# A change to a kernel

A Trainium2 kernel in Tile. Each change is traced through the code before it is run; then its result is given, and at the end why.

## The inputs

From the reference program:

~~~python
D_MODEL = 1024
BATCH = 1
SEQ = 1024
DEPTH = 1
N_RET_HEADS = 4
RET_QK_DIM = 128
RET_V_DIM = 2 * RET_QK_DIM
RET_QK_W = N_RET_HEADS * RET_QK_DIM
RET_V_W = N_RET_HEADS * RET_V_DIM
CHUNK = 128
ROPE_BASE = 10000.0
POOL_WINDOWS = (2, 4, 8, 16)
POOL_GROUPS = len(POOL_WINDOWS)
POOL_GROUP_DIM = 128
POOL_W = POOL_GROUPS * POOL_GROUP_DIM
D_FF = 4 * D_MODEL
IN_COLS = 2 * RET_QK_W + 2 * RET_V_W + POOL_W + 2 * D_MODEL
EPS = 1e-6
kernel_name = "hybrid_retention_pool_gated_block"
_drawn_inputs = setup_inputs
def setup_inputs(seed: int = 0) -> dict:
    key = jax.random.key(seed)
    ks = jax.random.split(key, 16)
    L = DEPTH
    f32 = jnp.float32
    def nrm(k, shape, fan_in):
        return jax.random.normal(k, shape, f32) * (fan_in ** -0.5)
    def gain(k, shape):
        return 1.0 + 0.02 * jax.random.normal(k, shape, f32)
    return {
        "x": jax.random.normal(ks[0], (BATCH, SEQ, D_MODEL), f32),
        "ln_mix": gain(ks[1], (L, D_MODEL)),
        "w_in": nrm(ks[2], (L, D_MODEL, IN_COLS), D_MODEL),
        "b_gate": 0.02 * jax.random.normal(ks[3], (L, 2 * D_MODEL), f32),
        "gn_gain": gain(ks[4], (L, RET_V_W)),
        "w_ret_up": nrm(ks[5], (L, RET_V_W, D_MODEL), RET_V_W),
        "pool_w": nrm(ks[6], (L, POOL_GROUPS, POOL_GROUP_DIM, POOL_GROUP_DIM), POOL_GROUP_DIM),
        "pool_scale": gain(ks[7], (L, POOL_W)),
        "w_pool_up": nrm(ks[8], (L, POOL_W, D_MODEL), POOL_W),
        "w_o": nrm(ks[9], (L, D_MODEL, D_MODEL), D_MODEL),
        "ln_mlp": gain(ks[10], (L, D_MODEL)),
        "w_up": nrm(ks[11], (L, D_MODEL, D_FF), D_MODEL),
        "w_down": nrm(ks[12], (L, D_FF, D_MODEL), D_FF),
        "ln_final": gain(ks[13], (D_MODEL,)),
    }
def setup_inputs(seed=0):
    import zlib
    import numpy as np
    out = dict(_drawn_inputs(seed))
    spreads = {}
    factors = {'ln_mix': 3.295,
     'b_gate': 8.0,
     'gn_gain': 30.74,
     'pool_scale': 23.947,
     'ln_mlp': 12.996,
     'ln_final': 7.477}
    for name, (base, spread) in spreads.items():
        noise = np.random.default_rng([zlib.crc32(name.encode()), seed]).standard_normal(out[name].shape)
        drawn = base * np.exp(spread * noise) if base else spread * noise
        out[name] = __import__('jax').numpy.asarray(drawn.astype(out[name].dtype))
    for name, factor in factors.items():
        out[name] = (out[name] * factor).astype(out[name].dtype)
    return out
~~~

## The kernel

This version passes the check below. Parts that the changes do not touch are left out, as marked.

~~~python
from contextlib import ExitStack
import numpy as np
import concourse.bass as bass
import concourse.tile as tile
from concourse import mybir
from concourse._compat import with_exitstack
from concourse.masks import make_identity
F32 = mybir.dt.float32
F32R = mybir.dt.float32r
AF = mybir.ActivationFunctionType
ALU = mybir.AluOpType
PSUM = bass.MemoryType.PSUM
P = 128
D = 1024
S = 1024
KT = D // P
TT = S // P
HALF = 512
NH = 4
DK = 128
DV = 256
CH = 128
WINDOWS = (2, 4, 8, 16)
DFF = 4096
NF = DFF // P
NJ = NF // 2
NLAST = 4
BUILD = ((0,), (1, 2), (3,), ())
POOLED = 3
RET = (5, 6, 7, 8)
EPS = 1e-6
GAMMA = [1.0 - 2.0 ** (-5.0 - h) for h in range(NH)]
V_LNM, V_GNG, V_BG, V_PSC, V_LNL, V_LNF, V_N = 0, 8, 16, 32, 36, 44, 52
@with_exitstack
def block_kernel(ctx: ExitStack, tc: tile.TileContext, a: dict, out: bass.AP):
    nc = tc.nc
    ctx.enter_context(nc.allow_low_precision("float32 operands are carried as exact pairs"))
    consts = ctx.enter_context(tc.tile_pool(name="consts", bufs=1))
    apool = ctx.enter_context(tc.tile_pool(name="apool", bufs=1))
    wpool = ctx.enter_context(tc.tile_pool(name="wpool", bufs=4))
    rpool = ctx.enter_context(tc.tile_pool(name="rpool", bufs=2))
    stat = ctx.enter_context(tc.tile_pool(name="stat", bufs=2))
    pmm = ctx.enter_context(tc.tile_pool(name="pmm", bufs=5, space=PSUM))
    paux = ctx.enter_context(tc.tile_pool(name="paux", bufs=3, space=PSUM))
    nc.scalar.preload_act_table_set("sigmoid_and_others")
    idle = apool.tile([P, HALF], mybir.dt.bfloat16, tag="a", name="idle", bufs=9)
    nc.vector.memset(idle, 0.0)
    awake = pmm.tile([P, HALF], F32, tag="mm", name="awake")
    for i in range(12):
        nc.tensor.matmul(awake, idle[:, :P], idle, start=True, stop=True)
    ident = consts.tile([P, P], F32, name="ident")
    make_identity(nc, ident)
    ones = consts.tile([P, 2], F32, name="ones")
    nc.gpsimd.memset(ones, 1.0)
    nhalf = consts.tile([P, 4], F32, name="nhalf")
    nc.gpsimd.memset(nhalf, -0.5)
    vec = consts.tile([P, V_N], F32, name="vec")
    decays = consts.tile([P, 3, NH], F32, name="decays")
    mask = consts.tile([P, NH, CH], F32, name="mask")
    corr = consts.tile([P, 4, 16], F32, name="corr")
    BUFS = {"h": 16, "r": 16, "a": 9}
    def a_tile(tag, name, dtype=F32, shape=(P, S)):
        return apool.tile(list(shape), dtype, tag=tag, name=name, bufs=BUFS[tag])
    def pair_tile(tag, name):
        return a_tile(tag, name, F32R, (P, 2, HALF))
    def mm_bank(name):
        return pmm.tile([P, HALF], F32, tag="mm", name=name)
    def aux_bank(name):
        return paux.tile([P, HALF], F32, tag="aux", name=name)
    def w_tile(name, dtype=F32R):
        return wpool.tile([P, 2 * S], dtype, tag="w", name=name)
    def load_raw(src, name):
        raw = rpool.tile([P, S], F32, tag="raw", name=f"raw_{name}")
        nc.sync.dma_start(raw, src)
        return raw
    def split_weights(raw, hi, lo, on_vector=False):
        if on_vector:
            nc.vector.tensor_copy(hi, raw)
        else:
            nc.scalar.activation(hi, raw, AF.Copy)
        nc.vector.tensor_tensor(lo, raw, hi.bitcast(F32), ALU.subtract)
    def load_split(src, hi, lo, name):
        split_weights(load_raw(src, name), hi, lo)
    def load_piece(src, name, cols=P, raw=None, on_vector=False):
        w = w_tile(name)
        raw = raw if raw is not None else load_raw(src, name)
        split_weights(raw, w[:, :S], w[:, S:], on_vector)
        return w.rearrange("p (s k j) -> p s k j", s=2, j=cols)
    def load_wide(src, name, raws=None):
        whi, wlo = w_tile(name + "_hi"), w_tile(name + "_lo")
        for i in range(2):
            sl = slice(i * S, (i + 1) * S)
            raw = raws[i] if raws else load_raw(src[i], f"{name}_{i}")
            split_weights(raw, whi[:, sl], wlo[:, sl])
        return [w.rearrange("p (k j) -> p k j", j=256) for w in (whi, wlo)]
    PASSES = ((0, 0), (0, 1), (1, 0))
    def product(ps, nk, stationary, moving):
        n = nk * len(PASSES)
        i = 0
        for k in range(nk):
            for sa, sb in PASSES:
                nc.tensor.matmul(
                    ps, stationary(k, sa), moving(k, sb), start=i == 0, stop=i == n - 1
                )
                i += 1
    def feature_major(ps, w, x, half, nk=KT, j0=0):
        product(
            ps, nk,
            lambda k, s: w[:, s, k, j0 : j0 + P],
            lambda k, s: x[k][half][:, s, :],
        )
    def split_pair(dst, src):
        nc.scalar.activation(dst[:, 0, :], src, AF.Copy)
        nc.vector.tensor_tensor(dst[:, 1, :], src, dst[:, 0, :].bitcast(F32), ALU.subtract)
    def split_scaled(dst, ps, scale):
        nc.scalar.activation(dst[:, 0, :], ps, AF.Copy, scale=scale)
        nc.vector.scalar_tensor_tensor(
            dst[:, 1, :], ps, scale, dst[:, 0, :].bitcast(F32), ALU.mult, ALU.subtract
        )
    def rstd_of(ssq, name, n):
        tag = f"rstd_{name}" if name[0] == "a" else "rstd"
        rstd = stat.tile([P, n], F32, tag=tag, name=f"rstd_{name}")
        if name[0] == "z":
            nc.scalar.activation(rstd, ssq, AF.Copy, scale=1.0 / D, bias=EPS)
        else:
            nc.vector.tensor_scalar(rstd, ssq, 1.0 / D, EPS, ALU.mult, ALU.add)
        nc.gpsimd.tensor_tensor(rstd, rstd, nhalf[:, :n], ALU.pow)
        return rstd
    def spread(rstd, n, name):
        ps = aux_bank(f"spread_{name}")
        for t in range(n):
            nc.tensor.transpose(
                ps[:, t * P : (t + 1) * P], rstd[:, t : t + 1].to_broadcast([P, P]), ident
            )
        return ps[:, : n * P]
    def token_rstd(sums, name):
        n = sums[0].shape[1] // P
        ps = aux_bank(f"sums_{name}")
        for t in range(n):
            for i, part in enumerate(sums):
                nc.tensor.matmul(
                    ps[:, t : t + 1], part[:, t * P : (t + 1) * P], ones[:, :1],
                    start=i == 0, stop=i == len(sums) - 1,
                )
        return spread(rstd_of(ps[:, :n], name, n), n, name)
    dram = ctx.enter_context(tc.tile_pool(name="dram", bufs=1, space=bass.MemoryType.DRAM))
    def dram_tile(name, shape):
        return dram.tile(list(shape), F32, name=name)
    def pair_dram(name, n):
        return dram_tile(name, (n, P, 2, HALF))
    def store_pair(dst, t):
        nc.gpsimd.dma_start(dst, t.bitcast(F32))
    def load_pair(t, src):
        nc.sync.dma_start(t.bitcast(F32), src)
    B11, B21, B22, T1, T2, T3, T4 = range(7)
    def seven(name, src, moving, done, late=False, after=None):
        raw = w_tile(f"raw_{name}", F32)
        nc.sync.dma_start(raw, src)
        raw = raw.rearrange("p (b j) -> p b j", b=4)
        a11, a12, a22, a21 = (raw[:, i, :] for i in range(4))
        tmp = w_tile(f"tmp_{name}", F32).rearrange("p (b j) -> p b j", b=4)
        p1, u2, u4, s3 = (tmp[:, i, :] for i in range(4))
        s1, s2, s4 = a21, a11, a12
        ws = {}
        def stationary(x, src, *adds):
            for dst, u, v in adds:
                nc.vector.tensor_tensor(dst, u, v, ALU.add)
            ws[x] = pair_tile("a", f"w{x}_{name}")
            split_pair(ws[x], src)
        def mult(ps, x, ks=range(4), start=True):
            for k in ks:
                for n, (sa, sb) in enumerate(PASSES):
                    nc.tensor.matmul(
                        ps, ws[x][:, sa, k * P : (k + 1) * P], moving[x][k][:, sb, :],
                        start=start and k == 0 and n == 0, stop=k == 3 and n == 2,
                        skip_group_check=not start,
                    )
        X, Y = mm_bank(f"ps_X{name}"), aux_bank(f"ps_Y{name}")
        Z, V = mm_bank(f"ps_Z{name}"), mm_bank(f"ps_V{name}")
        groups = {
            B11: (X, (a11,)),
            T2: (Y, (s2, (s3, a11, a21), (s1, a21, a22), (s2, s1, a11))),
            T1: (Z, (s1,)),
            T3: (V, (s3,)),
        }
        rest = range(4)
        if late:
            rest = (3,)
            for x, (ps, made) in groups.items():
                stationary(x, *made)
                mult(ps, x, range(3))
        def opening(x):
            ps, made = groups[x]
            if not late:
                stationary(x, *made)
            mult(ps, x, rest)
        def closing(ps, x, *made):
            stationary(x, *made)
            mult(ps, x, start=False)
        opening(B11)
        nc.scalar.activation(p1, X, AF.Copy)
        opening(T2)
        nc.vector.tensor_tensor(u2, p1, Y, ALU.subtract)
        closing(X, B21, a12)
        done(0, 0, X)
        if after:
            after()
        opening(T1)
        nc.vector.tensor_tensor(u4, u2, Z, ALU.add)
        opening(T3)
        done(1, 1, V, u4)
        closing(Z, B22, s4, (s4, a12, s2))
        done(0, 1, Z, u2)
        closing(V, T4, a22)
        done(1, 0, V, u2)
    def moving_blocks(lo, hi, given=True):
        l0, l1 = lo[:, :HALF], lo[:, HALF:]
        h0, h1 = hi[:, :HALF], hi[:, HALF:]
        if given:
            yield B11, l0
        nc.vector.tensor_tensor(l0, l0, l1, ALU.subtract)
        yield T1, l0
        nc.vector.tensor_tensor(l1, h1, l1, ALU.subtract)
        yield T3, l1
        if given:
            yield B22, h1
        nc.vector.tensor_tensor(h1, h1, l0, ALU.add)
        yield T2, h1
        if given:
            yield B21, h0
        nc.vector.tensor_tensor(h0, h1, h0, ALU.subtract)
        yield T4, h0
    xT = a["xT"].rearrange("(k p) t -> p k t", p=P)
    hT = [[None, None] for _ in range(KT)]
    nc.scalar.dma_start(vec, a["vec"])
    raw_q = rpool.tile([P, S], F32, tag="raw", name="raw_w_qT0")
    xt = [[None] * (KT // 2) for _ in range(2)]
    def load_xT(half, pairs=range(KT // 2)):
        for kp in pairs:
            xt[half][kp] = a_tile("r", f"xT{half}_{kp}", shape=(P, 2, HALF))
            nc.sync.dma_start(
                xt[half][kp], xT[:, 2 * kp : 2 * kp + 2, half * HALF : (half + 1) * HALF]
            )
    xs = []
    def load_x(half):
        for t in range(4 * half, 4 * half + 4):
            xs.append(a_tile("r", f"x_{t}"))
            nc.sync.dma_start(xs[t], a["x"][t * P : (t + 1) * P, :])
    xt[0][0] = a_tile("r", "xT0_0", shape=(P, 2, HALF))
    nc.sync.dma_start(raw_q[:, :HALF], a["w_fm"][0][:, :HALF])
    nc.scalar.dma_start(xt[0][0][:, 0, :], xT[:, 0, :HALF])
    nc.sync.dma_start(xt[0][0][:, 1, :], xT[:, 1, :HALF])
    load_xT(0, (1,))
    nc.sync.dma_start(raw_q[:, HALF:], a["w_fm"][0][:, HALF:])
    raw_k = load_raw(a["w_fm"][4], "w_kT0")
    load_xT(0, (2, 3))
    load_xT(1)
    R1 = a_tile("a", "R1")
    load_x(0)
    cosT, sinT = a_tile("r", "cosT"), a_tile("r", "sinT")
    nc.sync.dma_start(cosT, a["cosT"])
    nc.sync.dma_start(sinT, a["sinT"])
    raw_q1 = load_raw(a["w_fm"][1], "w_qT1")
    load_x(1)
    raw_v = [load_raw(a["w_v"][0][0], "w_v0_0")]
    raw_v.append(load_raw(a["w_v"][0][1], "w_v0_1"))
    for t, name in ((mask, "mask"), (decays, "decays"), (corr, "corr")):
        nc.sync.dma_start(t, a[name])
    def gained_half(half, ks=range(KT)):
        for k in ks:
            hT[k][half] = pair_tile("h", f"hT{k}_{half}")
            split_scaled(
                hT[k][half], xt[half][k // 2][:, k % 2, :], vec[:, V_LNM + k : V_LNM + k + 1]
            )
    w_q = w_tile("w_qT0").rearrange("p (s n) -> p s n", s=2)
    for sl in (slice(0, HALF), slice(HALF, S)):
        split_weights(raw_q[:, sl], w_q[:, 0, sl], w_q[:, 1, sl], on_vector=True)
        if sl.start == 0:
            gained_half(0, range(4))
    w_first = {"qT0": w_q.rearrange("p s (k j) -> p s k j", j=P)}
    w_first["kT0"] = load_piece(None, "w_kT0", raw=raw_k)
    gained_half(0, range(4, KT))
    gained_half(1)
    w_first["qT1"] = load_piece(None, "w_qT1", raw=raw_q1)
    rstd1 = []
    for half in range(2):
        sl = slice(half * HALF, (half + 1) * HALF)
        ssq = stat.tile([P, 4], F32, tag="ssq", name=f"ssq_a{half}")
        for t in range(4):
            xh = xs[half * 4 + t]
            nc.scalar.activation(xh, xh, AF.Square, accum_out=ssq[:, t : t + 1])
        rstd1.append(rstd_of(ssq, f"a{half}", 4))
        nc.vector.tensor_copy(R1[:, sl], spread(rstd1[half], 4, f"a{half}"))
        nc.vector.tensor_tensor(cosT[:, sl], cosT[:, sl], R1[:, sl], ALU.mult)
        nc.vector.tensor_tensor(sinT[:, sl], sinT[:, sl], R1[:, sl], ALU.mult)
    def rotary(*wanted):
        ws, dsts = {}, {}
        for col, name in wanted:
            w = w_first.pop(name, None)
            ws[name] = w if w is not None else load_piece(a["w_fm"][col], f"w_{name}")
            dsts[name] = a_tile("r", name)
        order = [(name, half) for half in range(2) for _, name in wanted]
        for name, half in order:
            dst = dsts[name]
            sl = slice(half * HALF, (half + 1) * HALF)
            ps = mm_bank(f"ps_{name}_{half}")
            feature_major(ps, ws[name], hT, half)
            tmp = a_tile("r", f"rot_{name}_{half}", shape=(P, HALF))
            nc.vector.tensor_tensor(dst[:, sl], ps, cosT[:, sl], ALU.mult)
            nc.vector.tensor_tensor(tmp[64:, :], ps[:64, :], sinT[:64, sl], ALU.mult)
            nc.vector.tensor_tensor(tmp[:64, :], ps[64:, :], sinT[64:, sl], ALU.mult)
            nc.vector.tensor_tensor(dst[:, sl], dst[:, sl], tmp, ALU.add)
        return [dsts[name] for _, name in wanted]
    def values(h):
        w = load_wide(a["w_v"][h], f"w_v{h}", raw_v if h == 0 else None)
        v = []
        for pr in range(TT // 2):
            vt = a_tile("r", f"v{h}_{pr}", F32R, (P, 2, 2, DV))
            ps = mm_bank(f"ps_v{h}_{pr}")
            half = pr // 2
            for i in range(2):
                c0 = (pr % 2 * 2 + i) * P
                product(
                    ps[:, i * DV : (i + 1) * DV], KT,
                    lambda k, s: hT[k][half][:, s, c0 : c0 + P],
                    lambda k, s: w[s][:, k, :],
                )
            for i in range(2):
                t = pr % 2 * 2 + i
                split_scaled(
                    vt[:, :, i, :], ps[:, i * DV : (i + 1) * DV], rstd1[half][:, t : t + 1]
                )
            v.append(vt)
        return v
    def exact(ps, lhs, rhs, start=True, stop=True):
        for n, (sa, sb) in enumerate(PASSES):
            nc.tensor.matmul(
                ps, lhs(sa), rhs(sb), start=start and n == 0, stop=stop and n == len(PASSES) - 1
            )
    retn_dram = dram_tile("retn_dram", (KT, P, S))
    def retain(h, qT, kT, v):
        kz, scm = [], []
        for half in range(2):
            ps = aux_bank(f"ps_kt{h}_{half}")
            for t in range(4):
                c = half * 4 + t
                nc.tensor.transpose(
                    ps[:, t * CH : (t + 1) * CH], kT[:, c * CH : (c + 1) * CH], ident
                )
            kz.append(pair_tile("r", f"kz{h}_{half}"))
            split_scaled(kz[half], ps, decays[:, 0, h : h + 1])
            ps = aux_bank(f"ps_s{h}_{half}")
            for t in range(4):
                c = half * 4 + t
                sl = slice(c * CH, (c + 1) * CH)
                nc.tensor.matmul(
                    ps[:, t * CH : (t + 1) * CH], kT[:, sl], qT[:, sl], start=True, stop=True
                )
            pc = ps.rearrange("p (c i) -> p c i", i=CH)
            nc.vector.tensor_tensor(
                pc, pc, mask[:, h : h + 1, :].to_broadcast([P, 4, CH]), ALU.mult
            )
            scm.append(pair_tile("r", f"scm{h}_{half}"))
            split_pair(scm[half], ps)
        def chunk(pairs, c):
            return lambda s: pairs[c // 4][:, s, c % 4 * CH : (c % 4 + 1) * CH]
        def v_of(c):
            return lambda s: v[c // 2][:, s, c % 2, :]
        qp = [pair_tile("r", f"qp{h}_{i}") for i in range(2)]
        for i in range(2):
            split_pair(qp[i], qT[:, i * HALF : (i + 1) * HALF])
        st = a_tile("r", f"st{h}", shape=(P, 4, DV))
        sp = []
        decay = float(GAMMA[h] ** CH)
        for pr in range(4):
            ps = aux_bank(f"ps_kv{h}_{pr}")
            sp.append(a_tile("r", f"sp{h}_{pr}", F32R, (P, 2, 2, DV)))
            for c in range(pr * 2, min(pr * 2 + 2, TT - 1)):
                i = c % 2
                pc = ps[:, i * DV : (i + 1) * DV]
                exact(pc, chunk(kz, c), v_of(c))
                new = st[:, c % 4, :]
                if c == 0:
                    nc.vector.tensor_copy(new, pc)
                else:
                    nc.vector.scalar_tensor_tensor(
                        new, st[:, (c - 1) % 4, :], decay, pc, ALU.mult, ALU.add
                    )
                split_pair(sp[pr][:, :, i, :], new)
        def st_of(c):
            return lambda s: sp[(c - 1) // 2][:, s, (c - 1) % 2, :]
        rn = []
        for half in range(2):
            rt = a_tile("a", f"rn{h}_{half}", shape=(P, 4, DV))
            bst = stat.tile([P, 4, 6], F32, tag="bst", name=f"bst{h}_{half}", bufs=2)
            mv = stat.tile([P, 4, 2], F32, tag="mv", name=f"mv{h}_{half}", bufs=2)
            rs = stat.tile([P, 4], F32, tag="rs", name=f"rs{h}_{half}", bufs=2)
            for pr in range(2):
                ps = aux_bank(f"ps_ret{h}_{half}_{pr}")
                for i in range(2):
                    c = half * 4 + pr * 2 + i
                    pc = ps[:, i * DV : (i + 1) * DV]
                    exact(pc, chunk(scm, c), v_of(c), stop=c == 0)
                    if c > 0:
                        exact(pc, chunk(qp, c), st_of(c), start=False)
                nc.scalar.activation(
                    rt[:, 2 * pr : 2 * pr + 2, :].rearrange("p c e -> p (c e)"), ps, AF.Copy
                )
            for t in range(4):
                nc.vector.bn_stats(bst[:, t, :], rt[:, t, :])
                nc.vector.bn_aggr(mv[:, t, :], bst[:, t, :])
            nc.vector.tensor_scalar(
                rs, mv[:, :, 1], decays[:, 2, h : h + 1], EPS, ALU.mult, ALU.add
            )
            nc.gpsimd.tensor_tensor(rs, rs, nhalf, ALU.pow)
            nc.vector.tensor_scalar(rs, rs, decays[:, 1, h : h + 1], None, ALU.mult)
            nb = stat.tile([P, 4], F32, tag="nb", name=f"nb{h}_{half}", bufs=2)
            nc.vector.scalar_tensor_tensor(nb, mv[:, :, 0], -1.0, rs, ALU.mult, ALU.mult)
            for t in range(4):
                nc.scalar.activation(
                    rt[:, t, :], rt[:, t, :], AF.Identity,
                    bias=nb[:, t : t + 1], scale=rs[:, t : t + 1],
                )
            rn.append(rt)
        return rn
    def transposed(h, rn):
        for e in range(2):
            dst = a_tile("a", f"retn{h}_{e}")
            for half in range(2):
                ps = aux_bank(f"ps_rt{h}_{e}_{half}")
                for t in range(4):
                    nc.tensor.transpose(
                        ps[:, t * P : (t + 1) * P], rn[half][:, t, e * P : (e + 1) * P], ident
                    )
                nc.scalar.activation(dst[:, half * HALF : (half + 1) * HALF], ps, AF.Copy)
            nc.gpsimd.dma_start(retn_dram[2 * h + e], dst)
    SUMS = (T2, T1, T3, T4)
    hx_dram = pair_dram("hx_dram", 16)
    def mixed_blocks(k):
        blocks = []
        for f in (k, k + 4):
            xf = a_tile("a", f"xf{f}")
            nc.gpsimd.dma_start(xf, a["xT"][f * P : (f + 1) * P, :])
            nc.scalar.activation(xf, xf, AF.Copy, scale=vec[:, V_LNM + f : V_LNM + f + 1])
            blocks.append(xf)
        for x, src in moving_blocks(*blocks, given=False):
            t = pair_tile("a", f"hs{x}_{k}")
            split_pair(t, src)
            store_pair(hx_dram[4 * SUMS.index(x) + k], t)
    q, k, v = [None] * NH, [None] * NH, [None] * NH
    q[0], k[0] = rotary((0, "qT0"), (NH, "kT0"))
    (q[1],) = rotary((1, "qT1"))
    v[0] = values(0)
    for h in range(NH):
        n = h + 1
        if n < NH:
            if n > 1:
                (q[n],) = rotary((n, f"qT{n}"))
            (k[n],) = rotary((NH + n, f"kT{n}"))
        rn = retain(h, q[h], k[h], v[h])
        if n < NH:
            transposed(h, rn)
        if n < NH:
            v[n] = values(n)
        for i in BUILD[h]:
            mixed_blocks(i)
    pw_raw = rpool.tile([P, HALF], F32, tag="raw", name="pw_raw")
    pw = pair_tile("r", "pw")
    nc.gpsimd.dma_start(pw_raw, a["pool_w"])
    split_pair(pw, pw_raw)
    yp_dram = pair_dram("yp_dram", 8)
    us = []
    def pool_input(g):
        w = load_piece(a["w_fm"][8 + g], f"w_pu{g}")
        u = a_tile("a", f"u{g}")
        for half in range(2):
            sl = slice(half * HALF, (half + 1) * HALF)
            ps = mm_bank(f"ps_pu{g}_{half}")
            feature_major(ps, w, hT, half)
            nc.vector.tensor_tensor(u[:, sl], ps, R1[:, sl], ALU.mult)
        us.append(u)
    def pool(g):
        win = WINDOWS[g]
        cur = u = us[g]
        two = w_tile(f"win{g}", F32).rearrange("p (i t) -> p i t", i=2)
        step = 1
        while step < win:
            nx = two[:, (step.bit_length() - 1) % 2, :]
            nc.vector.tensor_copy(nx[:, :step], cur[:, :step])
            nc.vector.tensor_tensor(nx[:, step:], cur[:, step:], cur[:, : S - step], ALU.add)
            cur = nx
            step *= 2
        nc.vector.tensor_tensor(cur[:, :16], cur[:, :16], corr[:, g, :], ALU.mult)
        nc.vector.scalar_tensor_tensor(cur, cur, 1.0 / win, u, ALU.mult, ALU.subtract)
        for half in range(2):
            pooled = pair_tile("a", f"pooled{g}_{half}")
            split_pair(pooled, cur[:, half * HALF : (half + 1) * HALF])
            ps = aux_bank(f"ps_pw{g}_{half}")
            exact(ps, lambda s: pw[:, s, g * P : (g + 1) * P], lambda s: pooled[:, s, :])
            dst = pair_tile("a", f"yps{g}_{half}")
            split_scaled(dst, ps, vec[:, V_PSC + g : V_PSC + g + 1])
            store_pair(yp_dram[2 * g + half], dst)
    hx = [[None] * 4 for _ in range(7)]
    for k in range(4):
        hx[B11][k], hx[B21][k], hx[B22][k] = hT[k][0], hT[k + 4][0], hT[k + 4][1]
    for g in range(4):
        pool_input(g)
    for g in range(POOLED):
        pool(g)
    for i, x in enumerate(SUMS):
        for k in range(4):
            hx[x][k] = pair_tile("r", f"hx{x}_{k}")
            load_pair(hx[x][k], hx_dram[4 * i + k])
    transposed(NH - 1, rn)
    ret_dram = dram_tile("ret_dram", (KT, P, S))
    sg_dram = dram_tile("sg_dram", (2 * KT, P, S))
    def mixer_unit(i, late=False, after=None):
        swish = i < 4
        f0 = i if swish else (i - 4) // 4 * KT + i % 4
        tiles = (f0, f0 + 4)
        o = [a_tile("h", f"mx{i}_{f}") for f in tiles]
        if swish:
            for m, f in enumerate(tiles):
                nc.gpsimd.dma_start(o[m], retn_dram[f])
        left = [2, 2]
        def done(m, half, ps, add=None):
            sl = slice(half * HALF, (half + 1) * HALF)
            dst, f = o[m][:, sl], tiles[m]
            sign = -1.0 if m else 1.0
            if swish:
                t = rpool.tile([P, 2, HALF], F32, tag="raw", name=f"sw{f}_{half}")
                z, sig = t[:, 0, :], t[:, 1, :]
            else:
                z = ps if add is None else dst
            y = ps
            if add is not None:
                nc.vector.tensor_tensor(z, add, ps, ALU.add)
                y = z
            if swish:
                nc.vector.scalar_tensor_tensor(z, y, sign, R1[:, sl], ALU.mult, ALU.mult)
                nc.scalar.activation(sig, z, AF.Sigmoid)
                nc.vector.scalar_tensor_tensor(
                    dst, dst, vec[:, V_GNG + f : V_GNG + f + 1], sig, ALU.mult, ALU.mult
                )
                nc.vector.tensor_tensor(dst, dst, z, ALU.mult)
            else:
                nc.vector.tensor_tensor(z, y, R1[:, sl], ALU.mult)
                nc.scalar.activation(
                    dst, z, AF.Sigmoid, scale=sign, bias=vec[:, V_BG + f : V_BG + f + 1]
                )
            left[m] -= 1
            if not left[m]:
                nc.gpsimd.dma_start(ret_dram[f] if swish else sg_dram[f], o[m])
        seven(f"mx{i}", a["w_mix"][i], hx, done, late=late, after=after)
    ORDER = (B11, T2, T1, T3, B21, B22, T4)
    rx_dram = pair_dram("rx_dram", 28)
    rx = [[None] * 4 for _ in range(7)]
    def ret_blocks(k):
        blocks = []
        for f in (k, k + 4):
            r = rpool.tile([P, S], F32, tag="raw", name=f"r{f}")
            nc.sync.dma_start(r, ret_dram[f])
            blocks.append(r)
        for x, src in moving_blocks(*blocks):
            t = pair_tile("a", f"rs{x}_{k}")
            split_pair(t, src)
            store_pair(rx_dram[4 * ORDER.index(x) + k], t)
    def load_rx():
        for i, x in enumerate(ORDER):
            for k in range(4):
                rx[x][k] = pair_tile("h" if x in (B11, T1, B22) else "r", f"rx{x}_{k}")
                load_pair(rx[x][k], rx_dram[4 * i + k])
    for i in range(12):
        mixer_unit(i, late=i == 0, after=load_rx if i == 11 else None)
        if i + POOLED < 4:
            pool(i + POOLED)
        if i in RET:
            ret_blocks(RET.index(i))
    m_dram = dram_tile("m_dram", (KT, P, S))
    def ret_unit(i, after=None):
        tiles = (i, i + 4)
        o = [a_tile("h", f"m{f}") for f in tiles]
        for m, f in enumerate(tiles):
            nc.gpsimd.dma_start(o[m], sg_dram[f])
        left = [2, 2]
        def done(m, half, ps, add=None):
            dst, y = o[m][:, half * HALF : (half + 1) * HALF], ps
            if add is not None:
                y = rpool.tile([P, HALF], F32, tag="raw", name=f"yr{tiles[m]}_{half}")
                nc.vector.tensor_tensor(y, add, ps, ALU.add)
            nc.vector.scalar_tensor_tensor(
                dst, y, -1.0 if m else 1.0, dst, ALU.mult, ALU.mult
            )
            left[m] -= 1
            if not left[m]:
                nc.gpsimd.dma_start(m_dram[tiles[m]], o[m])
        seven(f"ret{i}", a["w_ret"][i], rx, done, late=i == 0, after=after)
    ypT = []
    def load_pooled():
        for i in range(8):
            y = pair_tile("r", f"ypT{i}")
            load_pair(y, yp_dram[i])
            ypT.append(y)
    for i in range(4):
        ret_unit(i, after=load_pooled if i == 3 else None)
    ypT = [ypT[i : i + 2] for i in range(0, 8, 2)]
    mixT = []
    for f in range(KT):
        if f % 2 == 0:
            w = load_piece(a["w_pool"][f // 2], f"w_po{f}", cols=256)
        sm = w_tile(f"sm{f}", F32).rearrange("p (i t) -> p i t", i=2)
        nc.sync.dma_start(sm[:, 0, :], sg_dram[KT + f])
        nc.sync.dma_start(sm[:, 1, :], m_dram[f])
        pairs = []
        for half in range(2):
            y, m = (sm[:, i, half * HALF : (half + 1) * HALF] for i in range(2))
            ps = mm_bank(f"ps_yp{f}_{half}")
            feature_major(ps, w, ypT, half, nk=4, j0=(f % 2) * P)
            nc.vector.tensor_tensor(y, y, ps, ALU.mult)
            nc.vector.tensor_tensor(m, m, y, ALU.add)
            dst = pair_tile("h", f"mixT{f}_{half}")
            split_pair(dst, m)
            pairs.append(dst)
        mixT.append(pairs)
    x1_dram = dram_tile("x1_dram", (KT, P, S))
    act_dram = [dram_tile(f"act_dram{i}", (NJ, P, 2, HALF)) for i in range(3)]
    act_dram.append(dram_tile("act_dram3", (NJ, P, HALF)))
    sums2 = a_tile("a", "sums2", shape=(P, 2, HALF))
    def add_squares(sums, src, first, name, spare=None):
        if first:
            nc.scalar.activation(sums, src, AF.Square)
        else:
            sq = (spare or mm_bank)(f"sq_{name}")[:, : src.shape[1]]
            nc.scalar.activation(sq, src, AF.Square)
            nc.vector.tensor_tensor(sums, sums, sq, ALU.add)
    h2 = [[None] * 4 for _ in range(7)]
    for k in range(4):
# ... lines 638 to 642 left out
        for f, half in order:
            if f not in ws:
                x1[f] = a_tile("a", f"x1_{f}")
                nc.gpsimd.dma_start(x1[f], a["xT"][f * P : (f + 1) * P, :])
                ws[f] = load_piece(a["w_o"][f], f"w_o{f}")
                gained[f] = a_tile("r", f"gained{f}")
            sl = slice(half * HALF, (half + 1) * HALF)
            ps = mm_bank(f"ps_o{f}_{half}")
            feature_major(ps, ws[f], mixT, half)
            nc.vector.tensor_tensor(x1[f][:, sl], x1[f][:, sl], ps, ALU.add)
            add_squares(sums2[:, half, :], x1[f][:, sl], f == 0, f"{f}_{half}")
            nc.scalar.activation(
                gained[f][:, sl], x1[f][:, sl], AF.Copy,
                scale=vec[:, V_LNL + f : V_LNL + f + 1],
            )
        for f in (k, k + 4):
            nc.gpsimd.dma_start(x1_dram[f], x1[f])
        for x, src in moving_blocks(gained[k], gained[k + 4]):
            h2[x][k] = pair_tile("r" if k < 2 else "h", f"mv{x}_{k}")
            split_pair(h2[x][k], src)
    R2 = a_tile("a", "R2")
    for half in range(2):
        sl = slice(half * HALF, (half + 1) * HALF)
        nc.vector.tensor_copy(R2[:, sl], token_rstd([sums2[:, half, :]], f"b{half}"))
    def up(j):
        o = [a_tile(t, f"act{i}_{j}", shape=(P, 2, HALF)) for i, t in enumerate("rrhh")]
        b11, t2, b21, t1, t3, b22, t4 = (o[i // 2][:, i % 2, :] for i in range(7))
        R = [R2[:, :HALF], R2[:, HALF:]]
        def squared_relu(dst, src, half, op):
            nc.vector.scalar_tensor_tensor(dst, src, 0.0, R[half], op, ALU.mult)
            nc.scalar.activation(dst, dst, AF.Square)
        def done(m, half, ps, add=None):
            dst = ((b11, t3), (b21, b22))[m][half]
            if add is not None:
                nc.vector.tensor_tensor(dst, add, ps, ALU.add)
            squared_relu(dst, ps if add is None else dst, half, ALU.min if m else ALU.max)
            if (m, half) == (0, 1):
                nc.vector.tensor_tensor(t1, b11, t3, ALU.subtract)
                nc.vector.tensor_tensor(t3, b22, t3, ALU.subtract)
                nc.vector.tensor_tensor(t2, b22, t1, ALU.add)
                nc.gpsimd.dma_start(act_dram[0][j], o[0])
                nc.gpsimd.dma_start(act_dram[2][j], o[2])
            if (m, half) == (1, 0):
                nc.vector.tensor_tensor(t4, t2, b21, ALU.subtract)
                nc.gpsimd.dma_start(act_dram[1][j], o[1])
                nc.gpsimd.dma_start(act_dram[3][j], t4)
        seven(
            f"up{j}", a["w_up"][j], h2, done, late=j == 0,
            after=begin_down if j == NJ - 1 else None,
        )
    outT = out.rearrange("(f p) t -> f p t", p=P)
    UNITS = range(4)
    T0, TH = slice(0, HALF), slice(HALF, S)
    x1 = [None] * KT
    def load_x1(i):
        t = w_tile(f"x1b_{i}", F32).rearrange("p (h t) -> p h t", h=2)
        nc.vector.tensor_copy(t[:, :, :1], pu[i][:, 1:, :1].to_broadcast([P, 2, 1]))
        for h in range(2):
            x1[i + 4 * h] = t[:, h, :]
            nc.sync.dma_start(t[:, h, :], x1_dram[i + 4 * h])
    def load_row(j, name):
        t = a_tile("r", name)
        nc.sync.dma_start(t, a["w_down"][j * P : (j + 1) * P, :])
        return t[:, :HALF], t[:, HALF:]
    halves = {}
    def load_half(j, c, name):
        if j % 2 == 0:
            halves[c] = a_tile("r", f"{name}_{j}", shape=(P, 2, HALF))
            for i in range(2):
                nc.sync.dma_start(
                    halves[c][:, i, :],
                    a["w_down"][(j + i) * P : (j + i + 1) * P, c * HALF : (c + 1) * HALF],
                )
        return halves[c][:, j % 2, :]
    def load_act(i, j):
        t = a_tile("r", f"ad{i}_{j}", shape=(P, 2, HALF))
        nc.sync.dma_start(t, act_dram[i][j])
        return t[:, 0, :], t[:, 1, :]
    def row_sums(j, name):
        t = rpool.tile([P, 2, HALF], F32, tag="raw", name=f"{name}{j}")
        return t[:, 0, :], t[:, 1, :]
    def pair(src, name):
        t = pair_tile("h", name)
        split_pair(t, src)
        return t
    def add(dst, x, y):
        nc.vector.tensor_tensor(dst, x, y, ALU.add)
    def operands_a(j):
        (a11, a21), a22 = load_row(j, f"wa_lo{j}"), load_half(j + NJ, 1, "wa_hi")
        b11, t2 = load_act(0, j)
        first = pair(a11, f"da11_{j}"), pair(b11, f"db11_{j}")
        s1, s2 = row_sums(j, "sa")
        add(s1, a21, a22)
        add(s2, s1, a11)
        return first, (pair(s2, f"ds2_{j}"), pair(t2, f"dt2_{j}"))
    def operands_b(j):
        (a12, a22), a21 = load_row(j + NJ, f"wb_hi{j}"), load_half(j, 1, "wb_lo")
        b21, t1 = load_act(1, j)
        first = pair(a12, f"da12_{j}"), pair(b21, f"db21_{j}")
        s1, _ = row_sums(j, "sb")
        add(s1, a21, a22)
        return first, (pair(s1, f"ds1_{j}"), pair(t1, f"dt1_{j}"))
    def operands_c(j):
        (a11, a21), (a12, a22) = load_row(j, f"wc_lo{j}"), load_row(j + NJ, f"wc_hi{j}")
        t3, b22 = load_act(2, j)
        s3, s4 = row_sums(j, "sc")
        add(s3, a11, a21)
        first = pair(s3, f"ds3_{j}"), pair(t3, f"dt3_{j}")
        add(s4, a12, a22)
        add(s4, s4, s3)
        return first, (pair(s4, f"ds4_{j}"), pair(b22, f"db22_{j}"))
    t4s = {}
    def operands_d(j):
        a22 = load_half(j + NJ, 1, "wd_hi")
        if j % 2 == 0:
            t4s[0] = a_tile("r", f"ad3_{j}", shape=(P, 2, HALF))
            for i in range(2):
                nc.sync.dma_start(t4s[0][:, i, :], act_dram[3][j + i])
        return ((pair(a22, f"da22_{j}"), pair(t4s[0][:, j % 2, :], f"dt4_{j}")),)
    plan = [(ops, j) for ops in (operands_a, operands_b, operands_c, operands_d) for j in range(NJ)]
    ready = []
    def prepare(n):
        while len(ready) < min(n, len(plan)):
            ops, j = plan[len(ready)]
            ready.append(ops(j))
    def begin_down():
        prepare(2)
    for j in range(NJ):
        up(j)
    def step(banks, wx, j, start=True, units=UNITS, c0=0, n=HALF):
        w, x = wx
        for i in units:
            for m, (sa, sb) in enumerate(PASSES):
                nc.tensor.matmul(
                    banks[i][:, c0 : c0 + n], w[:, sa, i * P : (i + 1) * P],
                    x[:, sb, c0 : c0 + n],
                    start=start and j == 0 and m == 0, stop=j == NJ - 1 and m == 2,
                    skip_group_check=not start,
                )
    def four(name, tag="mm"):
        first = [mm_bank(f"{name}0")]
        return first + [(mm_bank if tag == "mm" else aux_bank)(f"{name}{i}") for i in range(1, 4)]
    sums_all = a_tile("a", "sums3")
    def spare(name):
        return a_tile("h", name, shape=(P, HALF))
    def run(n, j, first, second=None, start=(True, True)):
        prepare(n + 3)
        for banks, wx, st in zip((first, second), ready[n], start):
            step(banks, wx, j, start=st)
        ready[n] = None
    def sweep(s, *args, then=None, **kw):
        for j in range(NJ):
            run(s * NJ + j, j, *args, **kw)
            if then:
                then(j)
    X, Y = four("ps_dnX"), four("ps_dnY", "aux")
# ... lines 799 to 807 left out
    Z = four("ps_dnZ", "aux")
    def residual(j):
        if j % 2 == 0 and j < 8:
            load_x1(j // 2)
        if j % 2 == 1 and 2 < j < 11:
            i = j // 2 - 1
            add(x1[i][:, TH], x1[i][:, TH], u2[i])
            y = x1[i + 4][:, T0]
            nc.vector.tensor_tensor(y, y, u2[i], ALU.subtract)
# ... lines 817 to 819 left out
    V = four("ps_dnV")
    for i in UNITS:
        add(u4[i], u2[i], Z[i])
    def second_residual(j):
        if j < 4:
            add_squares(sums_all[:, T0], x1[j][:, T0], j == 0, f"z0_{j}", spare)
            y = x1[j + 4][:, TH]
            nc.vector.tensor_tensor(y, y, u4[j], ALU.subtract)
# ... lines 828 to 836 left out
    def gain(f, tokens):
        half, i = tokens is TH, f // 2
        if f % 2 == 0:
            gained[half, i] = a_tile("r", f"o{int(half)}_{i}", shape=(P, 2, HALF))
        nc.scalar.activation(
            gained[half, i][:, f % 2, :], x1[f][:, tokens], AF.Copy,
            scale=vec[:, V_LNF + f : V_LNF + f + 1],
        )
    def finish(i, t0, n, R3):
        o = gained[t0 >= HALF, i][:, :, t0 % HALF : t0 % HALF + n]
        nc.vector.tensor_tensor(
            o, o, R3.rearrange("p (o t) -> p o t", o=1).to_broadcast([P, 2, n]), ALU.mult
        )
        nc.sync.dma_start(
            outT[2 * i : 2 * i + 2, :, t0 : t0 + n].rearrange("f p t -> p f t"), o
        )
    def normalize(j):
        if j < 4:
            gain(2 * j, TH)
            gain(2 * j + 1, TH)
        if j == 3:
            R3 = token_rstd([sums_all[:, TH]], "z1")
            for i in UNITS:
                finish(i, HALF, HALF, R3)
        if 4 <= j < 8:
            gain(j - 4, T0)
# ... lines 863 to 866 left out
    def last(i, c0, n):
        for j in range(NJ - NLAST, NJ):
            step(V, ready[3 * NJ + j][0], j, start=False, units=(i,), c0=c0, n=n)
        y = x1[i + 4][:, c0 : c0 + n]
        nc.vector.tensor_tensor(y, y, V[i][:, c0 : c0 + n], ALU.subtract)
# ... lines 872 to 887 left out
        ps = token_rstd([sums_all[:, c], sq], f"z0_{c0}")
# ... lines 889 to 898 left out
    mask = np.zeros((P, NH, CH), np.float64)
# ... lines 900 to 915 left out
def _pieces(w, cols):
    k, n = w.shape[0] // P, w.shape[1] // cols
    return np.ascontiguousarray(
        w.reshape(k, P, n, cols).transpose(2, 1, 0, 3)
    )
def _wide(w):
    n = w.shape[1] // 256
    return np.ascontiguousarray(
        w.reshape(2, 4, P, n, 256).transpose(3, 0, 2, 1, 4).reshape(n, 2, P, S)
    )
def _units(w, first, second):
    k = w.reshape(2, 4, P, -1, P)
    blocks = [k[0][..., first, :], k[1][..., first, :], k[1][..., second, :], k[0][..., second, :]]
    return np.ascontiguousarray(np.stack(blocks).transpose(3, 2, 0, 1, 4)).reshape(-1, P, 2 * S)
def _columns(v):
    return np.asarray(v).reshape(-1, P).T
def kernel(**inputs):
# ... lines 933 to 962 left out
    aps = {
        k[3:-5]: nc.dram_tensor(k, v.shape, mybir.dt.from_np(v.dtype), kind="ExternalInput").ap()
        for k, v in arrays.items()
    }
    out = nc.dram_tensor("out_0_dram", (D, S), F32, kind="ExternalOutput").ap()
# ... lines 968 to 972 left out
~~~

## The check

Each version is built for the chip and then run in the instruction-level simulator with its race detector on. The run must end, and the outputs must be finite and agree with the reference within bounds. A version can fail by a data race, a semaphore race, a deadlock, NaN or inf, wrong values, a read of memory that it has not written, or a refusal by the build. The simulator fills memory that was never written with NaN and refuses most reads of bytes that still belong to an earlier tile. Tile gives a tile its slot at its first write; tiles of one tag take their slots in the order in which the code first writes them, while other ready work may be reordered; a deadlock over slots is found when the kernel is built.

## Change 1, to the kernel above

~~~diff
--- before.py
+++ after.py
@@ -25,9 +25,11 @@
 NF = DFF // P
 NJ = NF // 2
 NLAST = 4
-BUILD = ((0,), (1, 2), (3,), ())
-POOLED = 3
-RET = (5, 6, 7, 8)
+BUILD = ((0,), (1,), (2, 3), ())
+BESIDE = {
+    1: ("pool", 0), 3: ("pool", 1), 4: ("ret", 0), 5: ("pool", 2),
+    6: ("ret", 1), 7: ("pool", 3), 8: ("ret", 2), 9: ("ret", 3),
+}
 EPS = 1e-6
 GAMMA = [1.0 - 2.0 ** (-5.0 - h) for h in range(NH)]
 V_LNM, V_GNG, V_BG, V_PSC, V_LNL, V_LNF, V_N = 0, 8, 16, 32, 36, 44, 52
@@ -213,21 +215,18 @@
         done(0, 1, Z, u2)
         closing(V, T4, a22)
         done(1, 0, V, u2)
-    def moving_blocks(lo, hi, given=True):
+    def moving_blocks(lo, hi):
         l0, l1 = lo[:, :HALF], lo[:, HALF:]
         h0, h1 = hi[:, :HALF], hi[:, HALF:]
-        if given:
-            yield B11, l0
+        yield B11, l0
         nc.vector.tensor_tensor(l0, l0, l1, ALU.subtract)
         yield T1, l0
         nc.vector.tensor_tensor(l1, h1, l1, ALU.subtract)
         yield T3, l1
-        if given:
-            yield B22, h1
+        yield B22, h1
         nc.vector.tensor_tensor(h1, h1, l0, ALU.add)
         yield T2, h1
-        if given:
-            yield B21, h0
+        yield B21, h0
         nc.vector.tensor_tensor(h0, h1, h0, ALU.subtract)
         yield T4, h0
     xT = a["xT"].rearrange("(k p) t -> p k t", p=P)
@@ -434,19 +433,21 @@
                     )
                 nc.scalar.activation(dst[:, half * HALF : (half + 1) * HALF], ps, AF.Copy)
             nc.gpsimd.dma_start(retn_dram[2 * h + e], dst)
-    SUMS = (T2, T1, T3, T4)
-    hx_dram = pair_dram("hx_dram", 16)
+    ORDER = (B11, T2, T1, T3, B21, B22, T4)
+    hx_dram = pair_dram("hx_dram", 28)
     def mixed_blocks(k):
         blocks = []
         for f in (k, k + 4):
             xf = a_tile("a", f"xf{f}")
             nc.gpsimd.dma_start(xf, a["xT"][f * P : (f + 1) * P, :])
-            nc.scalar.activation(xf, xf, AF.Copy, scale=vec[:, V_LNM + f : V_LNM + f + 1])
+            nc.vector.scalar_tensor_tensor(
+                xf, xf, vec[:, V_LNM + f : V_LNM + f + 1], R1, ALU.mult, ALU.mult
+            )
             blocks.append(xf)
-        for x, src in moving_blocks(*blocks, given=False):
+        for x, src in moving_blocks(*blocks):
             t = pair_tile("a", f"hs{x}_{k}")
             split_pair(t, src)
-            store_pair(hx_dram[4 * SUMS.index(x) + k], t)
+            store_pair(hx_dram[4 * ORDER.index(x) + k], t)
     q, k, v = [None] * NH, [None] * NH, [None] * NH
     q[0], k[0] = rotary((0, "qT0"), (NH, "kT0"))
     (q[1],) = rotary((1, "qT1"))
@@ -469,7 +470,7 @@
     nc.gpsimd.dma_start(pw_raw, a["pool_w"])
     split_pair(pw, pw_raw)
     yp_dram = pair_dram("yp_dram", 8)
-    us = []
+    u_dram = dram_tile("u_dram", (4, P, S))
     def pool_input(g):
         w = load_piece(a["w_fm"][8 + g], f"w_pu{g}")
         u = a_tile("a", f"u{g}")
@@ -478,10 +479,10 @@
             ps = mm_bank(f"ps_pu{g}_{half}")
             feature_major(ps, w, hT, half)
             nc.vector.tensor_tensor(u[:, sl], ps, R1[:, sl], ALU.mult)
-        us.append(u)
+        nc.gpsimd.dma_start(u_dram[g], u)
     def pool(g):
         win = WINDOWS[g]
-        cur = u = us[g]
+        cur = u = load_raw(u_dram[g], f"u{g}")
         two = w_tile(f"win{g}", F32).rearrange("p (i t) -> p i t", i=2)
         step = 1
         while step < win:
@@ -501,19 +502,20 @@
             split_scaled(dst, ps, vec[:, V_PSC + g : V_PSC + g + 1])
             store_pair(yp_dram[2 * g + half], dst)
     hx = [[None] * 4 for _ in range(7)]
-    for k in range(4):
-        hx[B11][k], hx[B21][k], hx[B22][k] = hT[k][0], hT[k + 4][0], hT[k + 4][1]
     for g in range(4):
         pool_input(g)
-    for g in range(POOLED):
-        pool(g)
-    for i, x in enumerate(SUMS):
+    for i, x in enumerate(ORDER):
         for k in range(4):
-            hx[x][k] = pair_tile("r", f"hx{x}_{k}")
+            hx[x][k] = pair_tile("h" if x in (B11, B21, B22) else "r", f"hx{x}_{k}")
             load_pair(hx[x][k], hx_dram[4 * i + k])
     transposed(NH - 1, rn)
     ret_dram = dram_tile("ret_dram", (KT, P, S))
     sg_dram = dram_tile("sg_dram", (2 * KT, P, S))
+    gng = stat.tile([P, 2, KT], F32, tag="gng", name="gng", bufs=1)
+    for m in range(2):
+        nc.vector.tensor_scalar(
+            gng[:, m, :], vec[:, V_GNG : V_GNG + KT], -1.0 if m else 1.0, None, ALU.mult
+        )
     def mixer_unit(i, late=False, after=None):
         swish = i < 4
         f0 = i if swish else (i - 4) // 4 * KT + i % 4
@@ -527,32 +529,29 @@
             sl = slice(half * HALF, (half + 1) * HALF)
             dst, f = o[m][:, sl], tiles[m]
             sign = -1.0 if m else 1.0
+            y = ps
             if swish:
                 t = rpool.tile([P, 2, HALF], F32, tag="raw", name=f"sw{f}_{half}")
                 z, sig = t[:, 0, :], t[:, 1, :]
             else:
-                z = ps if add is None else dst
-            y = ps
+                z = dst
             if add is not None:
                 nc.vector.tensor_tensor(z, add, ps, ALU.add)
                 y = z
             if swish:
-                nc.vector.scalar_tensor_tensor(z, y, sign, R1[:, sl], ALU.mult, ALU.mult)
-                nc.scalar.activation(sig, z, AF.Sigmoid)
+                nc.scalar.activation(sig, y, AF.Sigmoid, scale=sign)
                 nc.vector.scalar_tensor_tensor(
-                    dst, dst, vec[:, V_GNG + f : V_GNG + f + 1], sig, ALU.mult, ALU.mult
-                )
-                nc.vector.tensor_tensor(dst, dst, z, ALU.mult)
+                    dst, dst, gng[:, m, f : f + 1], sig, ALU.mult, ALU.mult
+                )
+                nc.vector.tensor_tensor(dst, dst, y, ALU.mult)
             else:
-                nc.vector.tensor_tensor(z, y, R1[:, sl], ALU.mult)
                 nc.scalar.activation(
-                    dst, z, AF.Sigmoid, scale=sign, bias=vec[:, V_BG + f : V_BG + f + 1]
+                    dst, y, AF.Sigmoid, scale=sign, bias=vec[:, V_BG + f : V_BG + f + 1]
                 )
             left[m] -= 1
             if not left[m]:
                 nc.gpsimd.dma_start(ret_dram[f] if swish else sg_dram[f], o[m])
         seven(f"mx{i}", a["w_mix"][i], hx, done, late=late, after=after)
-    ORDER = (B11, T2, T1, T3, B21, B22, T4)
     rx_dram = pair_dram("rx_dram", 28)
     rx = [[None] * 4 for _ in range(7)]
     def ret_blocks(k):
@@ -572,10 +571,9 @@
                 load_pair(rx[x][k], rx_dram[4 * i + k])
     for i in range(12):
         mixer_unit(i, late=i == 0, after=load_rx if i == 11 else None)
-        if i + POOLED < 4:
-            pool(i + POOLED)
-        if i in RET:
-            ret_blocks(RET.index(i))
+        if i in BESIDE:
+            step, n = BESIDE[i]
+            (pool if step == "pool" else ret_blocks)(n)
     m_dram = dram_tile("m_dram", (KT, P, S))
     def ret_unit(i, after=None):
         tiles = (i, i + 4)
~~~

### Trace

**Step 1. The hunks in order.**
- Constants: `BUILD` becomes `((0,), (1,), (2, 3), ())`. `BESIDE` places `pool(0..3)` after mixer units 1, 3, 5, 7 and `ret_blocks(0..3)` after units 4, 6, 8, 9.
- `moving_blocks` loses `given` and always yields seven blocks.
- `ORDER` moves up; `hx_dram` grows from 16 to 28 pairs. `mixed_blocks` scales by gain and `R1` on VectorE and stores all seven.
- `us` is replaced by `u_dram`; `pool_input` stores `u`.
- `pool` reloads `u` with `load_raw`, tag "raw", two slots.
- `hx` is loaded for all seven operands: B11, B21, B22 in tag "h" (12 tiles), T2, T1, T3, T4 in tag "r" (16 tiles). The three early `pool` calls go.
- `gng` is a new stat tile of `[P, 2, KT]`.
- `mixer_unit.done` drops its `R1` products and uses `gng` and `scale=sign`.
- The mixer loop calls through `BESIDE`.

**Step 2. Does `moving_blocks` yield a block after it is overwritten?** B11 is `l0`, yielded before `l0 - l1` overwrites it; the caller runs `split_pair` before resuming. B22 is `h1`, yielded before `h1 + l0`; B21 is `h0`, yielded before `h1 - h0`. Tile tracks the reads against the later writes. The values are those of the former code.

**Step 3. Is `R1` applied exactly once?** `mixed_blocks` computes `xf * vec[...] * R1` with tensors `[P, S]` and a `[P, 1]` scalar, all in SBUF from partition 0, which is legal on VectorE. The seven blocks are linear in `xf`, and `R1` varies only along tokens, so the products arrive already normalized. `done` no longer multiplies by `R1`. The transposed-half subtraction mixes the two token halves, and scaling before the mix is the correct place. `R1` is written in the `rstd1` loop, before the first `mixed_blocks`. This closes.

**Step 4. Are the signs right in `done`?** The old value was `z = sign*y*R1`, then `gain*ret*sigmoid(z)*z`. The new one is `sigmoid(sign*y)`, then `dst * gng * sig`, then `* y`. With m = 1, `gng[:, 1, f]` carries -1 times the gain, so the product is the same. Index f runs 0..7 within `KT` = 8, and `V_GNG : V_GNG + KT` is columns 8 to 15. With `add is None`, `y = ps`: ScalarE and VectorE both read PSUM under Tile's ordering, and each instruction has one PSUM tensor input. For the gates, `z = dst` is written only with `add`, then read as `y`. Sound.

**Step 5. Does the rebinding of `step` and `n` hurt?** `step, n = BESIDE[i]` binds a name that `def step(...)` rebinds before `run` is first called; `pool` has its own local `step`. Functions using `n` have it as a parameter or a local. No fault.

**Step 6. Do the "h" slots suffice?** The 16 `hT` pairs are last read by `pool_input(3)`, printed before the `hx` loads. Twelve loads then take freed slots and four stay for `o`, two per unit. A unit's `o` tiles are released at its stores, so this works if each unit finishes.

**Step 7. Do the "r" slots suffice?** `BUFS["r"]` is 16. The retention tiles are dead after `retain(3)`, but `pw = pair_tile("r", "pw")` is still there, and `exact(ps, lambda s: pw[...])` reads it in every `pool`. The `hx` loop writes T2 (4), T1 (4), T3 (4), T4 (4): sixteen "r" tiles. With `pw` that is 17 for 16 slots. The first fifteen take the free slots; the sixteenth, `hx[T4][3]`, can only take the slot of `pw`, since the other fifteen are read until unit 11. So the load of `hx[T4][3]` waits for the last reader of `pw`, which is `pool(3)`.

**Step 8. The former code also had 17 for 16. Why could that resolve?** There, only `pool(3)` remained, printed after unit 0. Its input `us[3]` was resident in tag "a". Tag "a" held `u3`, and unit 0's seven weight pairs are written from `raw` without needing `hx`, so `pooled3_0` could get a ninth slot while unit 0's last product waited. `win3` had a "w" slot beside `raw` and `tmp`, and aux banks were free. The PE work of `pool(3)` was ready ahead of the T4 product, so `pw` could be freed. It wrote no "raw" tile.

**Step 9. Can `pool(3)` now run before unit 0's T4 product?** In the new loop it is called after unit 7 and begins with `load_raw(u_dram[3], "u3")`, a tile of tag "raw". Unit 0 is a swish unit (`i < 4`). Its final call is `done(1, 0, V, u2)`, which obtains a "raw" tile `sw4_0` (m = 1, f = 4, half = 0) and first writes it at `nc.vector.tensor_tensor(z, add, ps, ALU.add)`. That reads V after `closing(V, T4, a22)`, whose `mult` runs k = 0..3 and reads `moving[T4][3]`.

Tiles of one tag get their slots in code order, so `raw_u3` is behind `sw4_0`. The cycle is then:
- `sw4_0` first write waits for V;
- V waits for the matmul on `hx[T4][3]`;
- `hx[T4][3]` waits for the slot of `pw`;
- `pw` waits for `pool(3)`'s matmuls;
- these wait for `raw_u3`;
- `raw_u3` comes after `sw4_0` in its tag.

**Step 10. Could reordering break that cycle?** Other ready work may move, but the first writes in tag "raw" may not change order, and every other edge is a data or slot dependency. Independent chains block as well. `ret_blocks(0)`, after unit 4, loads `ret_dram[4]`, which unit 0 stores only when its m = 1 tile is done, and its "raw" tile also precedes `u3`. In "h", units 0 to 3 each keep the second `o` tile, filling the four spare slots before unit 4. In PSUM, each unit keeps its V bank of five. None of these can pass units 1 to 7 while T4 is missing.

**Step 11. Does anything fail before that?** `u_dram` is written by `pool_input(g)` in full (`[P, S]`) before `load_raw` reads it, with Tile tracking the DRAM tile. `hx_dram` has 28 entries, index `4 * ORDER.index(x) + k` up to 27, and `BUILD` covers k = 0, 1, 2, 3. `gng` adds 64 bytes a partition before padding, so the growth is small. In `mixed_blocks`, tag "a" holds `R1`, two `rn` tiles at most, two `xf` and passing `hs` tiles, within 9. No earlier fault appears. The omitted lines touch none of this.

**Step 12. Weighing.** The arithmetic, names, shapes and DRAM round trips hold. The slot cycle through `pw` and the sixteenth "r" tile is present on every schedule allowed by the tag order, and a slot deadlock is found when the kernel is built, before any value exists. The forecast is a deadlock at build.

Verdict before the run: it deadlocks (chance of passing: 4 in 100).

### Result

The version deadlocked.

~~~text
DeadlockException: Deadlock detected!
Tile hx6_3_2943 (needed by I-2944, InstDMACopy from kernel.py::156) is waiting for a slot of tag 'r' of pool 'apool' (bufs=16); all of that tag's slots are held by hx3_0_2905, hx3_1_2907, hx3_2_2909, hx3_3_2911, hx4_0_2897, hx4_1_2899, hx4_2_2901, hx4_3_2903, hx5_0_2913, hx5_1_2915, hx5_2_2917, hx5_3_2919, hx6_0_2937, hx6_1_2939, hx6_2_2941, pw_2647.
Tile mx2_6_3297 (needed by I-3299, InstDMACopy from kernel.py::526) is waiting for a slot of tag 'h' of pool 'apool' (bufs=16); all of that tag's slots are held by hx0_0_2889, hx0_1_2891, hx0_2_2893, hx0_3_2895, hx1_0_2921, hx1_1_2923, hx1_2_2925, hx1_3_2927, hx2_0_2929, hx2_1_2931, hx2_2_2933, hx2_3_2935, mx0_4_2980, mx1_1_3123, mx1_5_3124, mx2_2_3296.
If the tiles on a line above must be live at the same time, raise bufs= for their tag or give some of them another tag.
  line 966, in kernel: with tile.TileContext(nc, schedule_with_timeline_sim=True) as tc:
~~~

## Trying a fix

Step 7 found this: `hx6_3_2943` is `hx[T4][3]`, the sixteenth "r" load, and `pw_2647` holds the slot beside fifteen hx tiles. Step 9 gives the cycle through `load_raw`; the waiting `mx2_6_3297` follows from it. Moving `pw` suffices, because tag "a" loses `R1` after `pool_input(3)`.

~~~diff
--- before.py
+++ after.py
@@ -467,5 +467,5 @@
             mixed_blocks(i)
     pw_raw = rpool.tile([P, HALF], F32, tag="raw", name="pw_raw")
-    pw = pair_tile("r", "pw")
+    pw = pair_tile("a", "pw")
     nc.gpsimd.dma_start(pw_raw, a["pool_w"])
     split_pair(pw, pw_raw)
~~~

Tag "r" then holds exactly the sixteen `hx` tiles, so `hx[T4][3]` needs no later step. In "a", `pw` overlaps `R1`, two `rn` tiles and passing `u` tiles, then stands in for `R1` beside at most seven unit weights, within nine slots. No space is added. The risk is a second slot fault in "raw" or "w" around the moved `pool` and `ret_blocks` calls, but each fits in code order. Chance of passing: 88 in 100.

The patched version passed the check.

The run confirms that `pw` fits in tag "a" and that no second slot fault stood behind the first; the patched version was not run on a chip. The patch cures the fault for the check and keeps all of the change. It gives up an "a" slot, which after `pool_input(3)` is the one that the end of `R1` would have freed. The forecast's "at most seven unit weights" leaves out the `pooled`, `yps` and `rs` tiles, which also pass through "a".

## Why change 1 failed

The rule: a tile keeps its slot until its last use, and, by the slot rule of the check, tiles of one tag get slots in the order in which the code first writes them. A reader that must free a slot may therefore not queue behind work that waits for that slot. Before the change the count was also one too many. What protected these lines was that `pool(3)` followed unit 0 directly, read the resident `us[3]` and took no "raw" tile.

On a chip. The build stops while the instructions are being ordered, so no program exists and nothing reaches a chip.

The trace in hindsight. The forecast of a deadlock was right, and steps 7 and 9 decided it.

Step 10 is false in "units 0 to 3 each keep the second `o` tile, filling the four spare slots before unit 4". The four slots hold `mx0_4`, `mx1_1`, `mx1_5` and `mx2_2`, and unit 2's `mx2_6` already waits. Unit 1 keeps both tiles, because `sw1_0` comes after `sw4_0` in tag "raw", the order step 9 had used. "In PSUM, each unit keeps its V bank of five" is false too: unit 2 never reaches its V bank. Its `raw_mx2` comes after `win0` in tag "w", and `win0` is written from `raw_u0`, which is behind `sw4_0` in tag "raw".

The "raw" edge of step 9 fits the code but is not named in the message. Step 8 counts tag "a" one short. `R1` holds a slot there too, so `u3` and seven weight pairs would fill all nine; `pooled3_0` gets its slot from a weight pair whose products are done. No deciding step rested on left-out lines.

Step 3 already held what the repair uses: with `R1` applied in `mixed_blocks`, `done` no longer reads it. The patched version puts `pw` in tag "a" while `R1` is still live, and `pw` takes the place of `R1` in the count after `pool_input(3)`.

To carry over. When a change moves the last reader of a resident tile later in the code, count that tile against its tag's `bufs` together with the other tiles of the tag that are live before that reader has run, or are waiting for a slot. If the count is too high, check whether the reader now queues behind work that needs the slot it holds.
